# A change to a kernel

A Trainium2 kernel in Tile for eight cores. Each change is traced through the code before it is run; then its result is given, and at the end why.

## The inputs

From the reference program:

~~~python
D_MODEL = 1024
BATCH = 1
SEQ = 512
DEPTH = 2
RET_HEADS = 4
RET_QK_W = D_MODEL // 2
RET_V_W = D_MODEL
RET_QK_DIM = RET_QK_W // RET_HEADS
RET_V_DIM = RET_V_W // RET_HEADS
RET_CHUNK = 128
ROPE_BASE = 10000.0
SB_HEADS = 8
SB_W = D_MODEL // 2
SB_HEAD_DIM = SB_W // SB_HEADS
SB_BLOCK = 128
SSM_W = D_MODEL // 2
SSM_GROUP = 16
SSM_GROUPS = SSM_W // SSM_GROUP
SSM_STATE = 64
DT_MIN = 1e-3
DT_MAX = 1e-1
EPS = 1e-6
IN_SIZES = (RET_QK_W, RET_QK_W, RET_V_W, RET_V_W,
            SB_W, SB_W, SB_W, SB_W,
            SSM_W, SSM_W,
            D_MODEL, D_MODEL, D_MODEL)
IN_W = sum(IN_SIZES)
kernel_name = "hybrid_retention_stickbreak_s5_gated"
F32 = jnp.float32
_drawn_inputs = setup_float32
def setup_float32(seed: int = 0) -> dict:
    key = jax.random.key(0)
    ks = jax.random.split(key, 24)
    L = DEPTH
    def nrm(k, shape, std):
        return jax.random.normal(k, shape, F32) * std
    def gain(k, shape):
        return 1.0 + 0.05 * jax.random.normal(k, shape, F32)
    n_idx = jnp.arange(SSM_STATE, dtype=F32)
    a_re = -0.5 + 0.01 * jax.random.normal(ks[8], (L, SSM_GROUPS, SSM_STATE), F32)
    a_im = math.pi * n_idx + 0.01 * jax.random.normal(ks[9], (L, SSM_GROUPS, SSM_STATE), F32)
    log_dt = jax.random.uniform(ks[10], (L, SSM_GROUPS), F32, math.log(DT_MIN), math.log(DT_MAX))
    return {
        "x": jax.random.normal(ks[0], (BATCH, SEQ, D_MODEL), F32),
        "norm_g": gain(ks[1], (L, D_MODEL)),
        "w_in": nrm(ks[2], (L, D_MODEL, IN_W), D_MODEL ** -0.5),
        "ret_q_norm": gain(ks[3], (L, RET_QK_DIM)),
        "ret_k_norm": gain(ks[4], (L, RET_QK_DIM)),
        "ret_out_norm": gain(ks[5], (L, RET_V_W)),
        "sb_q_norm": gain(ks[6], (L, SB_HEAD_DIM)),
        "sb_k_norm": gain(ks[7], (L, SB_HEAD_DIM)),
        "ssm_a_re": a_re,
        "ssm_a_im": a_im,
        "ssm_log_dt": log_dt,
        "ssm_b_re": nrm(ks[11], (L, SSM_GROUPS, SSM_STATE, SSM_GROUP), (2 * SSM_GROUP) ** -0.5),
        "ssm_b_im": nrm(ks[12], (L, SSM_GROUPS, SSM_STATE, SSM_GROUP), (2 * SSM_GROUP) ** -0.5),
        "ssm_c_re": nrm(ks[13], (L, SSM_GROUPS, SSM_GROUP, SSM_STATE), SSM_STATE ** -0.5),
        "ssm_c_im": nrm(ks[14], (L, SSM_GROUPS, SSM_GROUP, SSM_STATE), SSM_STATE ** -0.5),
        "ssm_d": nrm(ks[15], (L, SSM_W), 1.0),
        "ssm_w_glu": nrm(ks[16], (L, SSM_W, SSM_W), SSM_W ** -0.5),
        "ssm_b_glu": nrm(ks[17], (L, SSM_W), 0.01),
        "proj_a": nrm(ks[18], (L, RET_V_W, D_MODEL), RET_V_W ** -0.5),
        "proj_b": nrm(ks[19], (L, SB_W, D_MODEL), SB_W ** -0.5),
        "proj_c": nrm(ks[20], (L, SSM_W, D_MODEL), SSM_W ** -0.5),
        "w_out": nrm(ks[21], (L, D_MODEL, D_MODEL), D_MODEL ** -0.5),
    }
def setup_float32(seed=0):
    import zlib
    import numpy as np
    out = dict(_drawn_inputs(seed))
    spreads = {}
    factors = {'ret_q_norm': 2.697,
     'sb_q_norm': 8.0,
     'sb_k_norm': 7.893,
     'ssm_a_re': 64.0,
     'ssm_a_im': 34.568,
     'ssm_log_dt': 35.36,
     'ssm_b_re': 49.016,
     'ssm_b_im': 48.352,
     'ssm_c_re': 48.824,
     'ssm_c_im': 49.096,
     'ssm_b_glu': 61.674}
    for name, (base, spread) in spreads.items():
        noise = np.random.default_rng([zlib.crc32(name.encode()), seed]).standard_normal(out[name].shape)
        drawn = base * np.exp(spread * noise) if base else spread * noise
        out[name] = __import__('jax').numpy.asarray(drawn.astype(out[name].dtype))
    for name, factor in factors.items():
        out[name] = (out[name] * factor).astype(out[name].dtype)
    return out
def setup_inputs():
    return {k: jnp.asarray(v).astype(jnp.bfloat16) for k, v in setup_float32(0).items()}
~~~

## The kernel

This version passes the check below. Parts that the changes do not touch are left out, as marked.

~~~python
import math
from contextlib import ExitStack
import ml_dtypes
import numpy as np
import concourse.bass as bass
from concourse import mybir
F32 = mybir.dt.float32
BF = mybir.dt.bfloat16
I32 = mybir.dt.int32
AF = mybir.ActivationFunctionType
OP = mybir.AluOpType
EPS = 1e-6
RG = [list(range(8))]
EIGHT = ("core_a", "core_b", "hbm")
S = 512
MAGIC = 12582912.0
TWO_PI = 6.283185
def input_shard_spec():
    return {
        "ssm_a_re": (None, EIGHT, None),
        "ssm_a_im": (None, EIGHT, None),
        "ssm_log_dt": (None, EIGHT),
        "ssm_b_re": (None, EIGHT, None, None),
        "ssm_b_im": (None, EIGHT, None, None),
        "ssm_c_re": (None, EIGHT, None, None),
        "ssm_c_im": (None, EIGHT, None, None),
        "ssm_d": (None, EIGHT),
        "ret_out_norm": (None, EIGHT),
    }
def _bf(a):
    return np.ascontiguousarray(np.asarray(a, np.float64).astype(np.float32).astype(ml_dtypes.bfloat16))
# ... lines 32 to 41 left out
    kd = np.exp(-lg[:, None] * (np.arange(S)[None, :] + 1)) * 128.0 ** -0.5
    kd = kd.reshape(4, 4, 128).transpose(0, 2, 1)
# ... lines 44 to 72 left out
def kernel(tc, ins, outs):
    nc = tc.nc
    V, A, PE, G = nc.vector, nc.scalar, nc.tensor, nc.gpsimd
    cst = _constants()
    dr = {k: nc.inline_tensor(v, name="cst_" + k) for k, v in cst.items()}
    ORDERED = {mybir.EngineType.SP, mybir.EngineType.PE, mybir.EngineType.Activation, mybir.EngineType.DVE, mybir.EngineType.Pool}
# ... lines 79 to 84 left out
    ):
        def psum(name):
            return pp.tile([128, 512], F32, tag="p", name=name)
        def psumb(name):
            return pp.tile([128, 1024], BF, tag="p", name=name)
        DEP = mybir.DependencyInfo(mybir.DependencyClass.Sync, mybir.DependencyReason.DATA)
        chain = []
        depth = [4]
        def after(ins, on):
            tc.add_manual_dep(ins.ins, on.ins.name, DEP, reason="pacing")
        def ld(out, in_, gate=None, paced=True):
            i = nc.sync.dma_start(out=out, in_=in_)
            if gate is not None:
                after(i, gate)
            if paced and len(chain) >= depth[0]:
                after(i, chain[-depth[0]])
            chain.append(i)
            return i
        xf = wp.tile([128, 4, 1024], BF, tag="w_o", name="xf")
        xin = ins["x"][0].rearrange("(b p) c -> b p c", p=128)
        mats = cp.tile([128, 9, 128], BF, name="mats")
        mview = dr["mats"][:, :].rearrange("p (n c) -> p n c", c=128)
        ident, n1024, n128, n256, blk, pm, tri, mones, ident2 = (mats[:, i, :] for i in range(9))
        vg = cp.tile([16, 128], BF, name="vg")
# ... lines 109 to 115 left out
        iot = cp.tile([128, 208], F32, name="iot")
        nc.sync.dma_start(out=iot[:], in_=dr["iot"][:, :])
        vt = cp.tile([64, 128], BF, name="vt")
        V.memset(vt[:], 0.0)
        ldt = cp.tile([1, 8], BF, name="ldt")
        one_row = cp.tile([1, 128], BF, name="one_row")
# ... lines 122 to 134 left out
        bn = cp.tile([128, 2, 8, 16], BF, name="bn")
        cn = cp.tile([64, 2, 2, 2, 64], BF, name="cn")
        def load_params():
            for ri, nm in enumerate(("re", "im")):
                for d in range(2):
                    ld(bn[64 * d:64 * d + 64, ri], ins["ssm_b_" + nm][:, :, :, :].rearrange("l g p m -> p (l g) m"))
                ld(cn[:, :, ri, 0, :], ins["ssm_c_" + nm][:, :, :, :].rearrange("l g m p -> (g m) l p"))
        diag = iot[:, 144:208]
        cosk = cp.tile([128, 2, 512], BF, name="cosk")
        cosq = cp.tile([128, 2, 512], BF, name="cosq")
        kd = cp.tile([128, 4], F32, name="kd")
        xr = cp.tile([64, 1024], BF, name="xr")
        def load_win(l, parts, gate=None, paced=True):
            w = win[l]
            def sec(t, c0, off, n):
                ld(t[:, :, c0:c0 + n], ins["w_in"][l, :, bass.ds(off, n)].rearrange("(k p) c -> p k c", p=128), gate, paced)
            def til(nm, n):
                w[nm] = wp.tile([128, 8, n], BF, name=f"w_{nm}{l}", tag=f"w_{nm}" + ("" if nm == "g" else str(l)))
                return w[nm]
# ... lines 154 to 178 left out
        def load_late(l, sec, til):
            sec(til("rz", 128), 0, pid * 128 + 2048, 128)
            if l == 0:
                ld(xr[:], ins["x"][0, bass.ds(pid * 64, 64), :])
            sec(til("g", 384), 0, pid * 384 + 6144, 384)
            sec(til("sz", 64), 0, pid * 64 + 4608, 64)
        def load_proj(l, parts=("glu", "b", "c", "a", "o"), w=None, gate=None):
            w = {} if w is None else w
            for nm, src, n in (("glu", "ssm_w_glu", 512), ("b", "proj_b", 1024), ("c", "proj_c", 1024), ("a", "proj_a", 1024), ("o", "w_out", 1024)):
                if nm not in parts:
                    continue
                if nm in "ao":
                    w[nm] = wp.tile([128, 8, 1024], BF, tag="w_" + nm, name="w_" + nm)
# ... lines 192 to 194 left out
                else:
                    w[nm] = wp.tile([128, 4, n], BF, tag="w_" + nm, name="w_" + nm)
# ... lines 197 to 201 left out
        def permute_glu(w):
            w["glup"] = wp.tile([128, 4, 512], BF, tag="w_glup", name="w_glup")
            for k in range(4):
                G.tensor_copy(w["glup"][:, k].rearrange("p (o r q) -> p o r q", o=4, q=16), w["glu"][:, k].rearrange("p (r o q) -> p o r q", o=4, q=16))
# ... lines 206 to 209 left out
        EXPLN = "natural_log_exp_and_others"
        SILU = "silu_and_others"
        A.preload_act_table_set(EXPLN)
        one = iot[:, 78:79]
        eps = cp.tile([128, 1], F32, name="eps")
        V.memset(eps[:], EPS)
        def rsqrt(out, in_):
            n = out.shape[0]
            A.activation(out, in_, AF.Ln, bias=eps[0:n])
            A.activation(out, out, AF.Exp, scale=-0.5)
        def T(shape, name, dt=F32):
            return cp.tile(shape, dt, name=name)
        cols = cp.tile([128, 64], F32, name="cols")
        dt_ = T([128, 8], "dt")
        ar, ai = T([128, 8, 9], "ar"), T([128, 8, 9], "ai")
        rsc = T([128, 2, 4, 64], "rsc")
        rho = T([128, 4], "rho")
        bbr, bbi = T([128, 8, 16], "bbr"), T([128, 8, 16], "bbi")
        cT = T([128, 2, 2, 64], "cT", BF)
        cTn = T([128, 2, 64], "cTn", BF)
        u = T([128, 8, 64], "u", BF)
        KD = T([128, 8, 64], "KD", BF)
        DD = T([128, 64], "DD", BF)
        CO = T([128, 2, 8, 2, 64], "CO", BF)
        H = T([128, 2, 2, 65], "H", BF)
        RH = T([128, 2, 2, 64], "RH")
        def load_cols_a():
            V.tensor_copy(vt[32:48, 64:128], vt[32:48, 0:64])
            pva = psumb("pva")
            PE.transpose(pva[:, 0:16], vt[32:48, :], ident[32:48, 32:48])
            A.activation(cols[:, 32:48], pva[:, 0:16], AF.Copy)
        def load_cols():
            pvt = psumb("pvt")
            PE.transpose(pvt[:, 0:32], vt[0:32, :], ident[0:32, 0:32])
            A.activation(cols[:, 0:32], pvt[:, 0:32], AF.Copy)
            A.activation(cols[:, 20:22], pvt[:, 20:22], AF.Copy, scale=0.375)
        def load_dt():
            pld = psum("pld")
            PE.matmul(pld[:, 0:8], lhsT=one_row[:], rhs=ldt[:], start=True, stop=True)
            A.activation(dt_[:], pld[:, 0:8], AF.Exp)
        gcol = cp.tile([128, 16], F32, name="gcol")
        HT0 = sp.tile([128, 8, 512], BF, tag="HT", name="HT0")
        ss = cp.tile([128, 4], F32, name="ss")
        rr = cp.tile([128, 4], F32, name="rr")
        def stat(b):
            jk = wp.tile([128, 1024], F32, tag=("w_b", "w_a")[b % 2], name="jk")
            if b % 2 == 0:
                A.activation(jk[:], xf[:, b], AF.Square, accum_out=ss[:, b:b + 1])
            else:
                V.scalar_tensor_tensor(jk[:], xf[:, b], 1.0, xf[:, b], OP.mult, OP.mult, accum_out=ss[:, b:b + 1])
        def rnorm(b):
            A.activation(rr[:, b:b + 1], ss[:, b:b + 1], AF.Ln, bias=eps[:], scale=1.0 / 1024)
            A.activation(rr[:, b:b + 1], rr[:, b:b + 1], AF.Exp, scale=-0.5)
        def scale(b):
            hr = wp.tile([128, 1024], BF, tag=("w_c", "w_glu", "w_g", "w_glup")[b], name="hr")
            V.tensor_scalar(hr[:], xf[:, b], rr[:, b:b + 1], None, OP.mult)
            return hr
        def tr(hr):
            pt = psumb("pt")
            for ct in range(8):
                PE.transpose(pt[:, ct * 128:(ct + 1) * 128], hr[:, ct * 128:(ct + 1) * 128], ident)
            return pt[:].rearrange("p (c t) -> p c t", t=128)
        def evac(b, pt3, nv):
            if nv:
                V.tensor_mul(HT0[:, 0:nv, b * 128:(b + 1) * 128], pt3[:, 0:nv], gcol[:, 0:nv].unsqueeze(2).to_broadcast([128, nv, 128]))
            for ct in range(nv, 8):
                A.activation(HT0[:, ct, b * 128:(b + 1) * 128], pt3[:, ct], AF.Copy, scale=gcol[:, ct:ct + 1])
        def warm(n, rhs=xf[:, 0, 0:512]):
            pw = psum("pw")
            for i in range(n):
                PE.matmul(pw[:], lhsT=ident, rhs=rhs, start=i == 0, stop=i == n - 1)
        def norm_gather(xh):
            pss = psum("pss")
            xg, sq = [], []
            for h in range(2):
                q_ = sp.tile([128, 4, 64], BF, tag=f"nsq{h}", name="nsq")
                A.activation(q_[:], xh[h][:], AF.Square)
                for ct in range(4):
                    PE.matmul(pss[:, 0:64], lhsT=n1024, rhs=q_[:, ct, :], start=h == 0 and ct == 0, stop=h == 1 and ct == 3)
                g_ = sp.tile([128, 4, 64], F32, tag=("gs", "rb")[h], name="xg")
                V.tensor_mul(g_[:], xh[h][:], gcol[:, 8 + 4 * h:12 + 4 * h].unsqueeze(2).to_broadcast([128, 4, 64]))
                xg.append(g_)
            r = sp.tile([128, 64], F32, tag="nr", name="nr")
            rsqrt(r[:], pss[:, 0:64])
            HT = sp.tile([128, 8, 8, 64], BF, tag="HT", name="HT")
            with tc.collective(replica_groups=RG, shared_outs=[HT[:, 0:4], HT[:, 4:8]], sems=2) as cc:
                hs = sp.tile([128, 8, 64], BF, tag="hs", name="hs")
                for h in range(2):
                    c4 = slice(4 * h, 4 * h + 4)
                    V.tensor_mul(hs[:, c4], xg[h][:], r[:].unsqueeze(1).to_broadcast([128, 4, 64]))
                    cc.remote_dma_broadcast_einops(HT[:, c4], hs[:, c4], remote_sem=cc.sems[h], repeat="R p c f -> S p c R f")
                for h in range(2):
                    cc.wait_inc(cc.sems[h], 16, acquire=[HT[:, 4 * h:4 * h + 4]])
            return HT[:].rearrange("p c r f -> p c (r f)")
        def param_pre():
# ... lines 305 to 308 left out
            def frac(out, in_, tmp):
                G.tensor_scalar(tmp, in_, MAGIC, MAGIC, OP.add, OP.subtract)
                G.tensor_sub(out, in_, tmp)
            f1, ft = T([128, 8], "f1"), T([128, 8], "ft")
            G.tensor_scalar(th[:], th[:], 1.0 / (2 * math.pi), None, OP.mult)
            frac(f1[:], th[:], ft[:])
            ang = T([128, 8, 19], "ang")
# ... lines 316 to 319 left out
            G.tensor_scalar(ang[:, :, 9:18], ang[:, :, 0:9], 0.25, None, OP.add)
            G.tensor_scalar(ang[:, :, 18:19], f1[:].unsqueeze(2), 0.5, None, OP.mult)
            angt = T([128, 8, 19], "angt")
            frac(ang[:], ang[:], angt[:])
            fs, xs = T([128, 4], "fs"), T([128, 4], "xs")
            for o, src in ((fs, f1), (xs, xx)):
                s4 = src[:].rearrange("p (a d) -> p a d", d=2)
                G.tensor_scalar(o[:], s4[:, :, 0], iot[:, 73:74], None, OP.mult)
                G.tensor_scalar(ft[:, 0:4], s4[:, :, 1], iot[:, 74:75], None, OP.mult)
                G.tensor_add(o[:], o[:], ft[:, 0:4])
            G.tensor_add(mg[:], mg[:], iot[:, 80:88].unsqueeze(2).to_broadcast([128, 8, 9]))
            return xx, xs, fs, ang, mg
        def param_rot(xx, xs, fs, ang, mg):
            rot = sp.tile([128, 2, 4, 64], F32, tag="pa2", name="rot")
            rott = sp.tile([128, 2, 4, 64], F32, tag="pa1", name="rott")
            iotk = iot[:, 9:73].unsqueeze(1).to_broadcast([128, 4, 64])
            V.tensor_mul(rot[:, 0], fs[:].unsqueeze(2).to_broadcast([128, 4, 64]), iotk)
            V.tensor_scalar(rot[:, 1], rot[:, 0], 0.25, None, OP.add)
            V.tensor_scalar(rott[:], rot[:], MAGIC, MAGIC, OP.add, OP.subtract)
            V.tensor_sub(rot[:], rot[:], rott[:])
            return xx, xs, ang, rot, mg
        def param_act(mid, xx, xs, ang, rot, mg):
            A.preload_act_table_set(SILU)
            tau = T([128, 8], "tau")
            A.activation(tau[:], xx[:], AF.Tanh, scale=0.5)
            sc = T([128, 8, 19], "sc")
            A.activation(sc[:], ang[:], AF.Sin, scale=TWO_PI)
            A.activation(rsc[:], rot[:], AF.Sin, scale=TWO_PI)
            mid()
            A.preload_act_table_set(EXPLN)
            A.activation(mg[:], mg[:], AF.Exp)
            A.activation(rho[:], xs[:], AF.Exp, scale=8.0)
            return xx, tau, sc, mg
        def param_inv():
            are, aim = cols[:, 32:40], cols[:, 40:48]
            t1, t2, t3 = T([128, 8], "t1"), T([128, 8], "t2"), T([128, 8], "t3")
            V.tensor_mul(t1[:], are, are)
            V.tensor_mul(t2[:], aim, aim)
            V.tensor_add(t3[:], t1[:], t2[:])
            V.reciprocal(t3[:], t3[:])
            return t1, t2, t3
        def param_post(inv, xx, tau, sc, mg):
            are, aim = cols[:, 32:40], cols[:, 40:48]
            t1, t2, t3 = inv
            em, e2, msk, den = T([128, 8], "em"), T([128, 8], "e2"), T([128, 8], "msk"), T([128, 8], "den")
            V.tensor_scalar(den[:], tau[:], -1.0, 1.0, OP.mult, OP.add)
            V.tensor_mul(msk[:], xx[:], xx[:])
            V.tensor_scalar(den[:], den[:], 0.05, None, OP.max)
# ... lines 368 to 371 left out
            V.tensor_mul(s2[:], sc[:, :, 18], sc[:, :, 18])
            V.scalar_tensor_tensor(em[:], tau[:], 2.0, den[:], OP.mult, OP.mult)
            V.tensor_scalar(e2[:], mg[:, :, 1], 1.0, None, OP.subtract)
            V.tensor_mul(ar[:], mg[:], sc[:, :, 9:18])
# ... lines 376 to 379 left out
            V.tensor_mul(t1[:], ai[:, :, 1], aim)
            V.scalar_tensor_tensor(nre[:], s2[:], -2.0, nr[:], OP.mult, OP.add)
            V.tensor_mul(t2[:], ai[:, :, 1], are)
            cr, ci = T([128, 8], "cr"), T([128, 8], "ci")
# ... lines 384 to 390 left out
        def param_bb(l, cr, ci):
            ls = slice(4 * l, 4 * l + 4)
            u1, u2 = T([128, 4, 16], f"u1{l}"), T([128, 4, 16], f"u2{l}")
            br, bi = bn[:, 0, ls], bn[:, 1, ls]
            crb = cr[:, ls].unsqueeze(2).to_broadcast([128, 4, 16])
            cib = ci[:, ls].unsqueeze(2).to_broadcast([128, 4, 16])
            G.tensor_mul(u1[:], br, crb)
            G.tensor_mul(u2[:], bi, cib)
            G.tensor_sub(bbr[:, ls], u1[:], u2[:])
            G.tensor_mul(u1[:], bi, crb)
            G.tensor_mul(u2[:], br, cib)
            G.tensor_add(bbi[:, ls], u1[:], u2[:])
        def param_c():
            pct = psumb("pct")
            for l in range(2):
                for ri in range(2):
                    PE.transpose(pct[:, (2 * l + ri) * 64:(2 * l + ri + 1) * 64], cn[:, l, ri].rearrange("p d c -> p (d c)"), ident[0:64, 0:64])
            V.tensor_copy(cT[:].rearrange("p a b c -> p (a b c)"), pct[:, 0:256])
            V.tensor_scalar(cTn[:], cT[:, :, 1, :], -1.0, None, OP.mult)
        def cm(l, E, outs, a, b, j0, op):
            ls = slice(4 * l, 4 * l + 4)
            sh = [128, 8, 4, 16]
            t = "ab"[E is G]
            a1 = sp.tile([128, 8, 64], F32, tag="p" + t + "1", name="pa1")
            a2 = sp.tile([128, 8, 64], F32, tag="p" + t + "2", name="pa2")
            for o, (x_, tab) in ((a1, a), (a2, b)):
                E.tensor_mul(o[:].rearrange("p n (g m) -> p n g m", m=16), x_.unsqueeze(1).to_broadcast(sh), tab[:, ls, j0:j0 + 8].rearrange("p g n -> p n g").unsqueeze(3).to_broadcast(sh))
            n = 64 // len(outs)
            for i, o in enumerate(outs):
                E.tensor_tensor(o, a1[:, :, n * i:n * i + n], a2[:, :, n * i:n * i + n], op)
        def param_W(l, ri, E):
            ls = slice(4 * l, 4 * l + 4)
            W = cp.tile([128, 8, 64], BF, name=f"W{ri}{l}", tag=f"W{ri}")
            t0, t1 = (ar, ai) if ri == 0 else (ai, ar)
            cm(l, E, [W[:]], (bbr[:, ls, :], t0), (bbi[:, ls, :], t1), 0, OP.add if ri else OP.subtract)
            return W
        def param_CO(l, ri, E):
            x_, c_i = (t.rearrange("p (g m) -> p g m", m=16) for t in ((cT[:, l, 0], cT[:, l, 1]) if ri == 0 else (cTn[:, l], cT[:, l, 0])))
            t0, t1 = ar, ai
            cm(l, E, [CO[:, ri, :, st, 32 * st:32 * st + 32] for st in range(2)], (x_, t0), (c_i, t1), 1, OP.subtract)
        def param_RH(l):
            for ri in range(2):
                G.tensor_copy(RH[:, ri], rho[:, 2 * l:2 * l + 2].unsqueeze(2).to_broadcast([128, 2, 64]))
            G.memset(RH[:, :, :, 0:1], 0.0)
        def params_mm(l, W):
            GIN = cp.tile([64, 2, 8, 128], BF, name=f"GIN{l}", tag="GIN")
            pg = [psumb("pgin0"), psumb("pgin1")]
            for ri in range(2):
                for n in range(8):
                    PE.transpose(pg[ri][0:64, n * 128:(n + 1) * 128], W[ri][:, n, :], ident)
            pk = psum("pkd")
            for d in range(8):
                PE.matmul(pk[0:64, d * 64:(d + 1) * 64], lhsT=W[0][:, d, :], rhs=cT[:, l, 0, :], start=True, stop=False)
                PE.matmul(pk[0:64, d * 64:(d + 1) * 64], lhsT=W[1][:, d, :], rhs=cTn[:, l, :], start=False, stop=True)
            A.activation(GIN[:, 0].rearrange("p n c -> p (n c)"), pg[0][0:64, :], AF.Copy)
            V.tensor_copy(GIN[:, 1].rearrange("p n c -> p (n c)"), pg[1][0:64, :])
            def kd_():
                V.tensor_mul(KD[0:64], pk[0:64, :].rearrange("p (n c) -> p n c", c=64), diag[0:64].unsqueeze(1).to_broadcast([64, 8, 64]))
                V.tensor_scalar(DD[0:64], ident[0:64, 0:64], cols[0:64, 24 + l:25 + l], None, OP.mult)
            l2 = slice(2 * l, 2 * l + 2)
            return dict(GIN=GIN, kd=kd_, c=rsc[:, 1, l2], s=rsc[:, 0, l2])
        prm = [None, None]
        pvg = psumb("pvg")
        PE.transpose(pvg[:, 0:16], vg[:], ident[0:16, 0:16])
        V.tensor_copy(gcol[:], pvg[:, 0:16])
        stat(0)
        rnorm(0)
        stat(1)
        warm(6)
        hr = [scale(0)]
        rnorm(1)
        load_dt()
        load_cols_a()
# ... lines 464 to 488 left out
        def layer(l, HT, xh):
            w = win[l]
            def proj_steps(nm, c0, n, out):
                def step(ct):
                    return PE.matmul(out, lhsT=w[nm][:, ct, c0:c0 + n], rhs=HT[:, ct, :], start=ct == 0, stop=ct == 7)
                return [lambda ct=ct: step(ct) for ct in range(8)]
            last = []
            def proj(nm, c0, n):
                p = psum("pj_" + nm)
                for f in proj_steps(nm, c0, n, p[0:n, :]):
                    last.append(f())
                return p
            rS = sp.tile([128, 4, 2, 64], BF, tag="rS", name="rS")
            rY = sp.tile([128, 4, 64], BF, tag="rY", name="rY")
            rA = sp.tile([128, 8, 64], BF, tag="rA", name="rA")
            rQ = sp.tile([128, 8, 64], BF, tag="rQ", name="rQ")
            rG = sp.tile([128, 8, 3, 64], BF, tag="rG", name="rG")
            stack = ExitStack()
            cc = stack.enter_context(tc.collective(replica_groups=RG, shared_outs=[rQ[:], rS[:], rY[:], rA[:], rG[:, :, 0:2], rG[:, :, 2:3]], sems=6))
            sA = sp.tile([128, 512], BF, tag="sA", name="sA")
            sQ = sp.tile([128, 512], BF, tag="sQ", name="sQ")
            sY = sp.tile([64, 8, 64], BF, tag="sY", name="sY")
            sS = sp.tile([64, 8, 2, 64], BF, tag="sS", name="sS")
            sG = sp.tile([128, 3, 512], BF, tag="sG", name="sG")
            sq = sp.tile([128, 512], BF, tag="sq", name="sq")
            kn = sp.tile([64, 512], BF, tag="kn", name="kn")
            gq = sp.tile([128, 1], F32, tag="gq", name="gq")
            qn = sp.tile([64, 512], BF, tag="qn", name="qn")
            rk4 = sp.tile([128, 4], F32, tag="rk4", name="rk4")
            sv = sp.tile([128, 4, 64], BF, tag="sv", name="sv")
            pvs = []
            def values(h):
                pv = psum("pv")
                for b in range(2):
                    tb = 2 * h + b
                    for ct in range(8):
                        PE.matmul(pv[:, b * 192:(b + 1) * 192], lhsT=HT[:, ct, tb * 128:(tb + 1) * 128], rhs=w["v"][:, ct, :], start=ct == 0, stop=ct == 7)
                pvs.append(pv)
            def values_sb(h):
                A.activation(sv[:, 2 * h:2 * h + 2, :], pvs[h][:, 0:384].rearrange("p (b c) -> p b c", b=2)[:, :, 128:192], AF.Copy)
            def qk1(nm, gc, p):
                sq = sp.tile([128, 512], BF, tag="rsq" + nm, name="rsq")
                A.activation(sq[:], p[:], AF.Square)
                g = sp.tile([128, 512], BF, tag="rg" + nm, name="rg")
                A.activation(g[:], p[:], AF.Copy, scale=cols[:, gc:gc + 1])
                return sq, g
            def qk2(nm, g, tab):
                pr = psum("prot")
                PE.matmul(pr[:], lhsT=pm, rhs=g[:], start=True, stop=True)
                a = sp.tile([128, 512], BF, tag="ra", name="ra")
                b = sp.tile([128, 512], BF, tag="rb", name="rb")
                c = sp.tile([128, 512], BF, tag="rc" + nm, name="rc")
                def vec():
                    V.tensor_mul(a[:], g[:], tab[:, 0, :])
                    V.tensor_mul(b[:], pr[:], tab[:, 1, :])
                    V.tensor_add(c[:], a[:], b[:])
                return c, vec
            cz = sp.tile([64, 512], F32, tag="cz", name="cz")
            def ssm_in():
                pcu = proj("cuz", 0, 128)
                A.activation(u[0:64], pcu[0:64, :].rearrange("p (c j) -> p j c", j=8), AF.Copy)
                A.activation(cz[:], pcu[64:128, :], AF.Copy)
            spb, ls, els, pzs, wts, sT = [], [], [], [], [], []
            def sb_scores(i):
                n = 512 - 128 * i
                p = psum("pz")
                PE.matmul(p[:, 0:n], lhsT=kn[:, 128 * i:128 * i + 128], rhs=qn[:, 128 * i:512], start=True, stop=True)
                az = sp.tile([128, n], F32, tag=f"az{i}", name="az")
                V.tensor_scalar(az[:], p[:, 0:n], rk4[:, i:i + 1], 30.0, OP.mult, OP.min)
                ls.append(az)
                pzs.append(p)
            def sb_exp(i):
                el = sp.tile([128, 512 - 128 * i], F32, tag=f"el{i}", name="el")
                A.activation(el[:], ls[i][:], AF.Exp)
                A.activation(el[:], el[:], AF.Ln, bias=one)
                els.append(el)
            def sb_soft(i):
                n = 512 - 128 * i
                s_ = sp.tile([128, n], BF, tag=f"sp{i}", name="spl")
                V.scalar_tensor_tensor(s_[:], pzs[i][:, 0:n], rk4[:, i:i + 1], els[i][:], OP.mult, OP.max)
                G.affine_select(s_[:, 0:128], s_[:, 0:128], [[1, 128]], OP.is_gt, 0.0, base=0, channel_multiplier=-1)
                spb.append(s_)
            def sb_sub(i):
                G.tensor_sub(ls[i][:], ls[i][:], els[i][:])
            def sb_after(i, p):
                n = 512 - 128 * i
                PE.matmul(p[:, 0:n], lhsT=tri, rhs=spb[i][:], start=True, stop=i == 3)
                for j in range(i + 1, 4):
                    PE.matmul(p[:, 128 * (j - i):n], lhsT=mones, rhs=spb[j][:], start=False, stop=j == 3)
            def sb_add(i, p):
                V.tensor_add(ls[i][:], ls[i][:], p[:, 0:512 - 128 * i])
            def sb_weight(i):
                wt = sp.tile([128, 512 - 128 * i], BF, tag=f"sp{i}", name="wt")
                A.activation(wt[:], ls[i][:], AF.Exp)
                G.affine_select(wt[:, 0:128], wt[:, 0:128], [[1, 128]], OP.is_gt, 0.0, base=0, channel_multiplier=-1)
                wts.append(wt)
            def ret_scores():
                for jb in range(4):
                    n = 512 - 128 * jb
                    p = psum("psc")
                    PE.matmul(p[:, 0:n], lhsT=kr[:, jb * 128:(jb + 1) * 128], rhs=qr[:, jb * 128:512], start=True, stop=True)
                    s_ = sp.tile([128, n], BF, tag=f"el{jb}", name="sT")
                    A.activation(s_[:], p[:, 0:n], AF.Copy)
                    G.affine_select(s_[:, 0:128], s_[:, 0:128], [[1, 128]], OP.is_ge, 0.0, base=0, channel_multiplier=-1)
                    sT.append(s_)
            qr = sp.tile([128, 512], BF, tag="qr", name="qr")
            v = sp.tile([128, 4, 128], BF, tag="v", name="v")
            def ssm_states():
                pX = [psum("pX0"), psum("pX1")]
                for ri in range(2):
                    for j in range(8):
                        for st in range(2):
                            g2 = slice(32 * st, 32 * st + 32)
                            PE.matmul(pX[st][:, ri * 64:ri * 64 + 64], lhsT=P["GIN"][g2, ri, 7 - j, :], rhs=u[g2, j, :], start=j == 0, stop=j == 7)
                return pX
            def ssm_scan(pX):
                m1 = sp.tile([128, 2, 2, 64], F32, tag="m1", name="m1")
                m2 = sp.tile([128, 2, 2, 64], F32, tag="m2", name="m2")
                Z = sp.tile([128, 2, 2, 64], F32, tag="Z", name="Z")
                gs = sp.tile([128, 2, 2, 64], F32, tag="gs", name="gs")
                for st in range(2):
                    X = pX[st][:, 0:128].rearrange("p (r k) -> p r k", r=2)
                    V.tensor_mul(m1[:, :, st], X, P["c"][:, st].unsqueeze(1).to_broadcast([128, 2, 64]))
                    V.tensor_mul(m2[:, 0, st], X[:, 1], P["s"][:, st])
                    V.tensor_mul(m2[:, 1, st], X[:, 0], P["s"][:, st])
                V.tensor_add(Z[:, 0], m1[:, 0], m2[:, 0])
                V.tensor_sub(Z[:, 1], m1[:, 1], m2[:, 1])
                fl = "p r s k -> p (r s k)"
                V.tensor_tensor_scan(gs[:].rearrange(fl), RH[:].rearrange(fl), Z[:].rearrange(fl), 0.0, OP.mult, OP.add)
                V.tensor_mul(m1[:], gs[:], P["c"].unsqueeze(1).to_broadcast([128, 2, 2, 64]))
                V.tensor_mul(m2[:, 0], gs[:, 1], P["s"])
                V.tensor_mul(m2[:, 1], gs[:, 0], P["s"])
                V.tensor_sub(H[:, 0, :, 1:65], m1[:, 0], m2[:, 0])
                V.tensor_add(H[:, 1, :, 1:65], m1[:, 1], m2[:, 1])
            pqk, prk = psum("pqk"), psum("prk")
            steps_q, steps = proj_steps("sqk", 0, 128, pqk[:]), proj_steps("rk", 0, 128, prk[:])
            first = [f() for f in steps_q[:4]]
# ... lines 626 to 630 left out
            def square_qk():
                A.activation(sq[:], pqk[:], AF.Square)
# ... lines 633 to 639 left out
            A.activation(kn[:], pqk[64:128, :], AF.Copy, scale=cols[64:128, 22 + l:23 + l])
            V.tensor_scalar(gq[0:64], cols[0:64, 22 + l:23 + l], 0.125, None, OP.mult)
            if l == 0:
                pcc = param_post(inv, *pact)
                param_RH(0)
            for f in steps[:4] if l == 0 else steps[4:]:
                f()
            pss = psum("psb")
            pst = psum("pst")
            PE.matmul(pss[0:64, :], lhsT=blk[0:64, 0:64], rhs=sq[0:64, :], start=True, stop=True)
            for i in range(4):
                PE.matmul(pst[:, i:i + 1], lhsT=sq[64:128, i * 128:(i + 1) * 128], rhs=blk[64:128, 64:65], start=True, stop=True)
            if l == 0:
                for f in steps[4:]:
                    f()
            r = sp.tile([64, 512], F32, tag="r", name="r")
            rsqrt(r[:], pss[0:64, :])
            rsqrt(rk4[:], pst[:, 0:4])
            V.scalar_tensor_tensor(qn[:], pqk[0:64, :], gq[0:64], r[:], OP.mult, OP.mult)
            if l == 0:
                param_bb(0, *pcc)
                param_c()
                P = [None, param_W(0, 1, G)]
            sqk, gk = qk1("rk", 18 + l, prk)
            prq = psum("prq")
            steps = proj_steps("rq", 0, 128, prq[:])
            for f in steps:
# ... lines 667 to 669 left out
            for jb in range(4):
                PE.matmul(pst[:, 4 + jb:5 + jb], lhsT=sqk[:, jb * 128:(jb + 1) * 128], rhs=n128[:, 0:1], start=True, stop=True)
            kr, vec_k = qk2("rk", gk, cosk)
            vec_k()
            sqq, gqq = qk1("rq", 16 + l, prq)
            rk = sp.tile([128, 4], F32, tag="rk", name="rk")
            rsqrt(rk[:], pst[:, 4:8])
            qc, vec_q = qk2("rq", gqq, cosq)
            psq = psum("psq")
            PE.matmul(psq[:], lhsT=n128, rhs=sqq[:], start=True, stop=True)
            for i in range(2):
                sb_exp(i)
# ... lines 682 to 687 left out
                sb_sub(i)
            values(1)
            sb_soft(2)
            sb_soft(3)
            if l == 0:
                P[0] = param_W(0, 0, V)
            rq = sp.tile([128, 512], BF, tag="rqn", name="rqn")
            rsqrt(rq[:], psq[:])
            vec_q()
            V.tensor_mul(qr[:], qc[:], rq[:])
            vs = sp.tile([128, 4], F32, tag="vs", name="vs")
            V.tensor_mul(vs[:], rk[:], kd[:])
            for tb in range(4):
                V.tensor_scalar(v[:, tb, :], pvs[tb // 2][:, (tb % 2) * 192:(tb % 2) * 192 + 128], vs[:, tb:tb + 1], None, OP.mult)
            ssm_in()
            values_sb(0)
            values_sb(1)
            if l == 0:
                param_CO(0, 1, G)
                param_CO(0, 0, G)
            pa4 = [psum("paf") for i in range(4)]
            for i in range(4):
                sb_after(i, pa4[i])
            for i in range(2):
                sb_add(i, pa4[i])
            P = params_mm(0, P) if l == 0 else prm[l]
            for i in range(2, 4):
                sb_add(i, pa4[i])
            for i in range(4):
                sb_weight(i)
            ret_scores()
            permute_glu(wpr[l])
            pX = ssm_states()
            ssm_scan(pX)
            if l == 0:
                P["kd"]()
            A.preload_act_table_set(SILU)
            def a2a(i, dst, src, pat):
                cc.remote_dma_broadcast_einops(dst, src, remote_sem=cc.sems[i], rearrange=pat, sizes={"k": 4} if "k" in pat else None)
            kp = "R (k p) S f -> S (R p) k f"
            hp = "R p S f -> S p R f"
            srz = sp.tile([128, 512], F32, tag="srz", name="srz")
            y2 = sp.tile([64, 512], F32, tag="y2", name="y2")
            ssz = sp.tile([64, 512], F32, tag="ssz", name="ssz")
            sqo = sp.tile([128, 512], BF, tag="sq", name="sqo")
            def gate(b, pg=None):
                pg = pg or proj("g", b * 128, 128)
                A.activation(sG[:, b, :], pg[:], AF.Tanh, scale=0.5)
            def ret_out():
                po = psum("po")
                for jb in range(4):
                    PE.matmul(po[:, jb * 128:512], lhsT=v[:, jb, :], rhs=sT[jb][:], start=jb == 0, stop=jb == 3)
                return po
            def ret_square(po):
                A.activation(sqo[:], po[:], AF.Square)
            def ret_send(po):
                V.scalar_tensor_tensor(sA[:], po[:], cols[:, 20 + l:21 + l], srz[:], OP.mult, OP.mult)
                a2a(3, rA[:], sA[:].rearrange("p (s f) -> p s f", f=64), hp)
            def ret_ms():
                pso = psum("pso")
                PE.matmul(pso[:], lhsT=n256, rhs=sqo[:], start=True, stop=True)
                A.activation(sQ[:], pso[:], AF.Copy)
                a2a(0, rQ[:], sQ[:].rearrange("p (s f) -> p s f", f=64), hp)
            def sb_out():
                pyb = psum("pyb")
                for i in range(4):
                    PE.matmul(pyb[0:64, i * 128:512], lhsT=sv[:, i, :], rhs=wts[i][:], start=i == 0, stop=i == 3)
                return pyb
            def sb_send(pyb):
                V.tensor_mul(sY[:].rearrange("p s f -> p (s f)"), pyb[0:64, :], ssz[:])
                a2a(1, rY[:], sY[:], kp)
            def ssm_out():
                py = psum("py")
                psz = psum("psz")
                side = proj_steps("sz", 0, 64, psz[64:128, :])
                side[0]()
                PE.matmul(py[0:64, :], lhsT=DD[:], rhs=u[:].rearrange("p j c -> p (j c)"), start=True, stop=False)
                for d in range(8):
                    if d < 7:
                        side[d + 1]()
                    PE.matmul(py[0:64, d * 64:512], lhsT=KD[:, d, :], rhs=u[:, 0:8 - d, :].rearrange("p j c -> p (j c)"), start=False, stop=False)
                for j in range(8):
                    for ri in range(2):
                        for st in range(2):
                            PE.matmul(py[0:64, j * 64:(j + 1) * 64], lhsT=CO[:, ri, j, st, :], rhs=H[:, ri, st, 0:64], start=False, stop=j == 7 and ri == 1 and st == 1)
                A.activation(y2[:], py[0:64, :], AF.Square)
                A.activation(ssz[:], psz[64:128, :], AF.Silu)
                pys.append(py)
            def ssm_gelu():
                py = pys[0]
                V.tensor_scalar(y2[:], y2[:], 0.044715, 1.0, OP.mult, OP.add)
                V.tensor_mul(y2[:], y2[:], py[0:64, :])
                A.activation(y2[:], y2[:], AF.Tanh, scale=0.7978845608028654)
            pys = []
            def ssm_send():
                py = pys[0]
                V.tensor_scalar(y2[:], y2[:], 1.0, None, OP.add)
                jsc = "p (j s c) -> p j s c"
                V.tensor_mul(sS[:, :, 0, :].rearrange("p s (c j) -> p j s c", j=8), y2[:].rearrange(jsc, j=8, s=8), py[0:64, :].rearrange(jsc, j=8, s=8))
                a2a(2, rS[:].rearrange("p k b f -> p k (b f)"), sS[:].rearrange("p s b f -> p s (b f)"), kp)
            x_ = sp.tile([128, 4, 64], F32, tag="ra", name="rx")
            y_ = sp.tile([128, 4, 64], F32, tag="y1", name="ry")
            t_ = sp.tile([128, 4, 64], F32, tag="rb", name="rt")
            ya = sp.tile([128, 4, 2, 64], BF, tag="ya", name="ya")
            sv2 = rQ[:].rearrange("p (h e) f -> p h e f", e=2)
            ua = rA[:].rearrange("p (h e) f -> p h e f", e=2)
            rn_steps = [
                lambda: V.scalar_tensor_tensor(x_[:], sv2[:, :, 0], EPS, sv2[:, :, 1], OP.add, OP.add),
                lambda: V.tensor_scalar(y_[:].bitcast(I32), x_[:].bitcast(I32), -0.5, 1597463007.0, OP.mult, OP.add),
                lambda: V.tensor_mul(t_[:], y_[:], y_[:]),
                lambda: V.tensor_mul(x_[:], t_[:], x_[:]),
                lambda: V.scalar_tensor_tensor(t_[:], x_[:], -10.0 / 3.0, x_[:], OP.add, OP.mult),
                lambda: V.scalar_tensor_tensor(y_[:], t_[:], 5.0, y_[:], OP.add, OP.mult),
                lambda: V.tensor_mul(ya[:], ua, y_[:].unsqueeze(2).to_broadcast([128, 4, 2, 64])),
            ]
            def rn(n):
                if len(rn_steps) == 7:
                    cc.wait_inc(cc.sems[0], 16, acquire=[rQ[:]])
                    cc.wait_inc(cc.sems[3], 16, acquire=[rA[:]])
                for _ in range(min(n, len(rn_steps))):
                    rn_steps.pop(0)()
            def gate_send(b0, b1, i):
                a2a(i, rG[:, :, b0:b1], sG[:, b0:b1].rearrange("p b (s f) -> p b s f", f=64), "R p b S f -> S p R b f")
# ... lines 811 to 815 left out
            po = ret_out()
            ret_square(po)
            pyb = sb_out()
            ssm_gelu()
            ret_ms()
            gate(1)
            ret_send(po)
            ssm_send()
            sb_send(pyb)
            gate_send(0, 2, 4)
            gate(2)
            gate_send(2, 3, 5)
            rn(7)
            if l == 1:
                xb = sp.tile([128, 8, 64], BF, tag="rgrk", name="xb")
                for h in range(2):
                    G.tensor_copy(xb[:, 4 * h:4 * h + 4], xh[h][:])
            for i, t in ((1, rY[:]), (2, rS[:]), (4, rG[:, :, 0:2]), (5, rG[:, :, 2:3])):
                cc.wait_inc(cc.sems[i], 16, acquire=[t])
            stack.close()
            W = wpr[l]
            gts = rG[:].rearrange("p r b f -> p (r b) f")
            if l == 0:
                param_bb(1, *pcc)
                prm[1] = [param_W(1, 0, G), param_W(1, 1, G)]
            def prj(lhs, rhs, nk, p, c0, c1):
                for ct in range(c0, c1):
                    for k in range(nk):
                        PE.matmul(p[:, (ct - c0) * 64:(ct - c0 + 1) * 64], lhsT=lhs[:, k, ct * 128:(ct + 1) * 128], rhs=rhs[:, k, :], start=k == 0, stop=k == nk - 1)
            def gated(m, b, c0, p):
                n = m.shape[1]
                V.scalar_tensor_tensor(m, gts[:, 8 * b + c0:8 * b + c0 + n], 1.0, p[:, 0:64 * n].rearrange("p (c f) -> p c f", f=64), OP.add, OP.mult)
            def glu():
                pgl = psum("pgl")
                for o in range(4):
                    for k in range(4):
                        i = PE.matmul(pgl[:, o * 64:(o + 1) * 64], lhsT=W["glup"][:, k, o * 128:(o + 1) * 128], rhs=rS[:, k, 0, :], start=k == 0, stop=k == 3)
                        last.append(i)
                ym = sp.tile([128, 4, 64], F32, tag="y1", name="ym")
                gl = sp.tile([128, 4, 64], F32, tag="az2", name="gl")
                bgl = cols[:, 4 * l:4 * l + 4].unsqueeze(2).to_broadcast([128, 4, 64])
                V.scalar_tensor_tensor(gl[:], pgl[:, 0:256].rearrange("p (o f) -> p o f", f=64), 0.5, bgl, OP.mult, OP.add)
                V.scalar_tensor_tensor(ym[:], rS[:, :, 0, :], 0.25, rS[:, :, 1, :], OP.mult, OP.mult)
                A.activation(gl[:], gl[:], AF.Tanh, scale=0.5)
                if l == 0:
                    A.preload_act_table_set(EXPLN)
                yc = sp.tile([128, 4, 64], BF, tag="yc", name="yc")
                V.scalar_tensor_tensor(yc[:], gl[:], 1.0, ym[:], OP.add, OP.mult)
                return yc
            ya8 = ya[:].rearrange("p h e f -> p (h e) f")
            mb = sp.tile([128, 8, 64], F32, tag="srz", name="mb")
            ma = sp.tile([128, 8, 64], F32, tag="y2", name="ma")
            last.clear()
            yc = glu()
            if l == 0:
                depth[0] = 4
                load_win(1, 0, gate=last[0])
                load_win(1, 1)
            for h in range(2):
                pb = psum("pb")
                prj(W["b"], rY[:], 4, pb, 4 * h, 4 * h + 4)
                gated(mb[:, 4 * h:4 * h + 4], 1, 4 * h, pb)
            for h in range(2):
                pa = psum("pa")
                c4 = slice(4 * h, 4 * h + 4)
                prj(W["a"], ya8, 8, pa, 4 * h, 4 * h + 4)
                gated(ma[:, c4], 0, 4 * h, pa)
                V.tensor_add(ma[:, c4], ma[:, c4], mb[:, c4])
            mh = []
            for h in range(2):
                pc = psum("pc")
                prj(W["c"], yc[:], 4, pc, 4 * h, 4 * h + 4)
                mc = sp.tile([128, 4, 64], F32, tag=("gs", "az1")[h], name="mc")
                gated(mc[:], 2, 4 * h, pc)
                m = sp.tile([128, 4, 64], BF, tag=f"mh{h}", name="mh")
                V.tensor_add(m[:], ma[:, 4 * h:4 * h + 4], mc[:])
                mh.append(m)
            if l == 0:
                ptx = psumb("ptx")
                for ct in range(8):
                    PE.transpose(ptx[:, ct * 64:(ct + 1) * 64], xr[:, ct * 128:(ct + 1) * 128], ident[0:64, 0:64])
                for h in range(2):
                    A.activation(xh[h][:].rearrange("p a b -> p (a b)"), ptx[:, 256 * h:256 * h + 256], AF.Copy)
                px = [psum("px0"), psum("px1")]
                def wo(k, ct):
                    PE.matmul(px[ct // 4][:, (ct % 4) * 64:(ct % 4 + 1) * 64], lhsT=W["o"][:, k, ct * 128:(ct + 1) * 128], rhs=mh[k // 4][:, k % 4, :], start=k == 0 and ct % 4 == 0, stop=k == 7 and ct % 4 == 3)
                for ct in range(8):
                    for k in range(4):
                        wo(k, ct)
                x1 = []
                for h in range(2):
# ... lines 907 to 909 left out
                    t = sp.tile([128, 4, 64], F32, tag=f"x1{h}", name="x1")
                    V.scalar_tensor_tensor(t[:], px[h][:, 0:256].rearrange("p (c f) -> p c f", f=64), 0.5, xh[h][:], OP.mult, OP.add)
                    x1.append(t)
                return x1
            pf = [[psum("pf") for c in range(2)] for h in range(2)]
            for k in range(4):
                for h in range(2):
                    PE.matmul(pf[h][k // 2][64 * h:64 * h + 64, (k % 2) * 128:(k % 2 + 1) * 128], lhsT=xb[:, 4 * h + k, :], rhs=ident2, start=k % 2 == 0, stop=False)
            oa = sp.tile([128, 2, 8, 256], BF, tag="HT", name="oa")
            with tc.collective(replica_groups=RG, shared_outs=[oa[:, 0], oa[:, 1]], sems=2) as cc:
                for half, c in ((0, 0), (0, 1), (1, 0), (1, 1)):
                    for k in range(4 * half, 4 * half + 4):
                        for h in range(2):
                            PE.matmul(pf[h][c][64 * h:64 * h + 64, 0:256], lhsT=mh[half][:, k % 4, :], rhs=W["o"][:, k, 512 * h + 256 * c:512 * h + 256 * c + 256], start=False, stop=k == 7)
                    if half == 0:
                        continue
                    ob = sp.tile([128, 256], BF, tag=("sQ", "sA")[c], name="ob")
                    A.activation(ob[0:64, :], pf[0][c][0:64, 0:256], AF.Copy, scale=0.5)
                    V.tensor_scalar(ob[64:128, :], pf[1][c][64:128, 0:256], 0.5, None, OP.mult)
                    cc.remote_dma_broadcast_einops(oa[:, c], ob[:], remote_sem=cc.sems[c], repeat="R p f -> S p R f")
                ov = outs[0][0].rearrange("(r q) (h c f) -> h c q r f", r=8, h=2, c=2)
                for c in range(2):
                    cc.wait_inc(cc.sems[c], 16, acquire=[oa[:, c]])
                    nc.sync.dma_start(out=ov[0, c], in_=oa[0:64, c])
                    nc.scalar.dma_start(out=ov[1, c], in_=oa[64:128, c])
        load_win(0, 1)
        wpr[0] = load_proj(0)
        xh = [sp.tile([128, 4, 64], F32, tag=f"xT{h}", name="xT") for h in range(2)]
        x1 = layer(0, HT0, xh)
        HT1 = norm_gather(x1)
        prm[1] = params_mm(1, prm[1])
        prm[1]["kd"]()
        warm(6, mats[:, 0:4].rearrange("p n c -> p (n c)"))
        param_CO(1, 0, G)
        param_CO(1, 1, G)
        param_RH(1)
        layer(1, HT1, x1)
~~~

## The check

Each version is built for the chip and then run in the instruction-level simulator with its race detector on. The run must end, and the outputs must be finite and agree with the reference within bounds. A version can fail by a data race, a semaphore race, a deadlock, NaN or inf, wrong values, a read of memory that it has not written, or a refusal by the build. The simulator fills memory that was never written with NaN and refuses most reads of bytes that still belong to an earlier tile. Tile gives a tile its slot at its first write; tiles of one tag take their slots in the order in which the code first writes them, while other ready work may be reordered; a deadlock over slots is found when the kernel is built. The race detector takes semaphore waits and drains, with what follows from them, as order. Queue order serves between TensorE's matmuls and transposes, except in the row-tile case below; on another engine it does not order a compute instruction's write after an earlier compute instruction's read, whatever the distance. It also counts as data races, when nothing orders them, two engines on one PSUM bank and 32-partition quadrant, reads included; two matmuls from different row tiles of one tiling mode into one bank and quadrant; and two Pool instructions in which different Q7 cores both read or both write the same 16 partitions, the cores being counted from each operand's start partition. A wait on an engine's compute instruction covers its earlier compute instructions. Most reads of SBUF or PSUM bytes last written under another tensor's name are refused, padding included.

## Change 1, to the kernel above

~~~diff
--- before.py
+++ after.py
@@ -438,17 +438,19 @@
             for ri in range(2):
                 for n in range(8):
                     PE.transpose(pg[ri][0:64, n * 128:(n + 1) * 128], W[ri][:, n, :], ident)
-            pk = psum("pkd")
-            for d in range(8):
-                PE.matmul(pk[0:64, d * 64:(d + 1) * 64], lhsT=W[0][:, d, :], rhs=cT[:, l, 0, :], start=True, stop=False)
-                PE.matmul(pk[0:64, d * 64:(d + 1) * 64], lhsT=W[1][:, d, :], rhs=cTn[:, l, :], start=False, stop=True)
             A.activation(GIN[:, 0].rearrange("p n c -> p (n c)"), pg[0][0:64, :], AF.Copy)
             V.tensor_copy(GIN[:, 1].rearrange("p n c -> p (n c)"), pg[1][0:64, :])
-            def kd_():
+            def kd_mm():
+                pk = psum("pkd")
+                for d in range(8):
+                    PE.matmul(pk[0:64, d * 64:(d + 1) * 64], lhsT=W[0][:, d, :], rhs=cT[:, l, 0, :], start=True, stop=False)
+                    PE.matmul(pk[0:64, d * 64:(d + 1) * 64], lhsT=W[1][:, d, :], rhs=cTn[:, l, :], start=False, stop=True)
+                return pk
+            def kd_(pk):
                 V.tensor_mul(KD[0:64], pk[0:64, :].rearrange("p (n c) -> p n c", c=64), diag[0:64].unsqueeze(1).to_broadcast([64, 8, 64]))
                 V.tensor_scalar(DD[0:64], ident[0:64, 0:64], cols[0:64, 24 + l:25 + l], None, OP.mult)
             l2 = slice(2 * l, 2 * l + 2)
-            return dict(GIN=GIN, kd=kd_, c=rsc[:, 1, l2], s=rsc[:, 0, l2])
+            return dict(GIN=GIN, kd_mm=kd_mm, kd=kd_, c=rsc[:, 1, l2], s=rsc[:, 0, l2])
         prm = [None, None]
         pvg = psumb("pvg")
         PE.transpose(pvg[:, 0:16], vg[:], ident[0:16, 0:16])
@@ -697,8 +699,6 @@
             V.tensor_mul(qr[:], qc[:], rq[:])
             vs = sp.tile([128, 4], F32, tag="vs", name="vs")
             V.tensor_mul(vs[:], rk[:], kd[:])
-            for tb in range(4):
-                V.tensor_scalar(v[:, tb, :], pvs[tb // 2][:, (tb % 2) * 192:(tb % 2) * 192 + 128], vs[:, tb:tb + 1], None, OP.mult)
             ssm_in()
             values_sb(0)
             values_sb(1)
@@ -713,14 +713,18 @@
             P = params_mm(0, P) if l == 0 else prm[l]
             for i in range(2, 4):
                 sb_add(i, pa4[i])
+            for tb in range(4):
+                V.tensor_scalar(v[:, tb, :], pvs[tb // 2][:, (tb % 2) * 192:(tb % 2) * 192 + 128], vs[:, tb:tb + 1], None, OP.mult)
             for i in range(4):
                 sb_weight(i)
+            pX = ssm_states()
+            if l == 0:
+                pkd = P["kd_mm"]()
             ret_scores()
             permute_glu(wpr[l])
-            pX = ssm_states()
             ssm_scan(pX)
             if l == 0:
-                P["kd"]()
+                P["kd"](pkd)
             A.preload_act_table_set(SILU)
             def a2a(i, dst, src, pat):
                 cc.remote_dma_broadcast_einops(dst, src, remote_sem=cc.sems[i], rearrange=pat, sizes={"k": 4} if "k" in pat else None)
@@ -825,7 +829,7 @@
             gate_send(0, 2, 4)
             gate(2)
             gate_send(2, 3, 5)
-            rn(7)
+            rn(6)
             if l == 1:
                 xb = sp.tile([128, 8, 64], BF, tag="rgrk", name="xb")
                 for h in range(2):
@@ -851,12 +855,13 @@
                     for k in range(4):
                         i = PE.matmul(pgl[:, o * 64:(o + 1) * 64], lhsT=W["glup"][:, k, o * 128:(o + 1) * 128], rhs=rS[:, k, 0, :], start=k == 0, stop=k == 3)
                         last.append(i)
-                ym = sp.tile([128, 4, 64], F32, tag="y1", name="ym")
+                ym = sp.tile([128, 4, 64], F32, tag="Z", name="ym")
                 gl = sp.tile([128, 4, 64], F32, tag="az2", name="gl")
                 bgl = cols[:, 4 * l:4 * l + 4].unsqueeze(2).to_broadcast([128, 4, 64])
                 V.scalar_tensor_tensor(gl[:], pgl[:, 0:256].rearrange("p (o f) -> p o f", f=64), 0.5, bgl, OP.mult, OP.add)
                 V.scalar_tensor_tensor(ym[:], rS[:, :, 0, :], 0.25, rS[:, :, 1, :], OP.mult, OP.mult)
                 A.activation(gl[:], gl[:], AF.Tanh, scale=0.5)
+                rn(1)
                 if l == 0:
                     A.preload_act_table_set(EXPLN)
                 yc = sp.tile([128, 4, 64], BF, tag="yc", name="yc")
@@ -876,19 +881,20 @@
                 prj(W["b"], rY[:], 4, pb, 4 * h, 4 * h + 4)
                 gated(mb[:, 4 * h:4 * h + 4], 1, 4 * h, pb)
             for h in range(2):
+                pc = psum("pc")
+                c4 = slice(4 * h, 4 * h + 4)
+                prj(W["c"], yc[:], 4, pc, 4 * h, 4 * h + 4)
+                mc = sp.tile([128, 4, 64], F32, tag=("gs", "az1")[h], name="mc")
+                gated(mc[:], 2, 4 * h, pc)
+                V.tensor_add(mb[:, c4], mb[:, c4], mc[:])
+            mh = []
+            for h in range(2):
                 pa = psum("pa")
                 c4 = slice(4 * h, 4 * h + 4)
                 prj(W["a"], ya8, 8, pa, 4 * h, 4 * h + 4)
                 gated(ma[:, c4], 0, 4 * h, pa)
-                V.tensor_add(ma[:, c4], ma[:, c4], mb[:, c4])
-            mh = []
-            for h in range(2):
-                pc = psum("pc")
-                prj(W["c"], yc[:], 4, pc, 4 * h, 4 * h + 4)
-                mc = sp.tile([128, 4, 64], F32, tag=("gs", "az1")[h], name="mc")
-                gated(mc[:], 2, 4 * h, pc)
                 m = sp.tile([128, 4, 64], BF, tag=f"mh{h}", name="mh")
-                V.tensor_add(m[:], ma[:, 4 * h:4 * h + 4], mc[:])
+                V.tensor_add(m[:], ma[:, c4], mb[:, c4])
                 mh.append(m)
             if l == 0:
                 ptx = psumb("ptx")
@@ -938,7 +944,7 @@
         x1 = layer(0, HT0, xh)
         HT1 = norm_gather(x1)
         prm[1] = params_mm(1, prm[1])
-        prm[1]["kd"]()
+        prm[1]["kd"](prm[1]["kd_mm"]())
         warm(6, mats[:, 0:4].rearrange("p n c -> p (n c)"))
         param_CO(1, 0, G)
         param_CO(1, 1, G)
~~~

### Trace

1. The diff, in order.
- `params_mm`: the 16 `pkd` matmuls move into `kd_mm()`, which returns `pk`. `kd_` takes `pk` as an argument, and the dict gains `kd_mm`. One PSUM slot of tag "p" is taken later.
- `layer`: the four `v[:, tb, :]` scalings (V, reading `pvs`) move below `sb_add(3)`.
- `ssm_states()` and, for l == 0, `kd_mm` move ahead of `ret_scores()` on PE.
- `rn(7)` becomes `rn(6)`, and `rn(1)` is called inside `glu`. `ym` changes tag from "y1" to "Z".
- The gated sum becomes b, then c added in place into `mb`, then a. `mc`, `pc`, `pa`, `ma` and `mh` are reordered.
- The tail calls `prm[1]["kd"](prm[1]["kd_mm"]())`.
- Partly or wholly left out: `_constants`, `load_proj`, `load_win`, `param_post`, `param_pre`, the pool opening, and lines 626-639, 667-669, 682-687, 811-815. Nothing below guesses at them.

2. Names. `kd_mm` closes over `W`, the list passed as `P`. Rebinding the outer `P` to the dict does not alter that list. By the call, `W[1]` comes from `param_W(0, 1, G)` and `W[0]` from `param_W(0, 0, V)`. `pkd` is set and used under the same `l == 0`. For l = 1, `params_mm(1, prm[1])` receives the list before `prm[1]` becomes the dict.

3. Is W overwritten before the later `kd_mm` reads it? Tags `W0` and `W1` are next written by `param_W(1, ...)`, after `stack.close()` in layer 0. Those writes follow the kd matmuls in code, and the slot release depends on every accessor, the matmuls included. `cT` and `cTn` are not rewritten.

4. The kd accumulation. For each d, a `start=True` matmul is followed directly by `start=False` into the same 64 columns. The Trainium skill's PSUM page says that `first_mm` clears bits over the bank, not data. Group d is complete before group d+1 clears its bits, for d = 0 and d = 4 alike. Nothing else writes that bank.

5. Can PSUM slots form a cycle now that `pvs[0]` and `pvs[1]` live longer? PSUM has eight banks per partition, and each tile fills one; the pool's `bufs` is unseen. For l = 0 after `values(1)`, PE writes `pcu`, four `paf`, `pgin0` and `pgin1`. `pcu` is freed by the two A copies in `ssm_in`, which wait only on PE. Without any `paf` release, the live tiles would be 2 `pvs` + 4 `paf` + 2 `pgin` = 8. The old code had 4 + 2 + 1 (`pkd`) = 7 of these.

6. Is that eighth slot a trap? V's order is `sb_add(0)`, `sb_add(1)`, the GIN copy from `pg[1]`, `sb_add(2)`, `sb_add(3)`, and then the v scalings. The first two adds precede the GIN copy and need only `paf0`, `paf1` and `ls`, so they free two slots before V needs `pgin1`. With those released, the live tiles are `pvs` 2, `paf2`, `paf3` and two `pgin`, which is 6. The v scalings wait on `vs` and `pvs`, both ready. No PE tile needed before them waits on the scalings, since slots are taken from a free pool. Even without the two releases the set fits in eight.

7. The next tiles are `pX0` and `pX1`: 6 + 2 = 8 at worst. `sb_add(2)`, `sb_add(3)` and the scalings do not read pX, so V drains them. `pkd` can take the slot of `pgin0`, which A frees in the GIN copy ahead of `sb_weight`. Then `psc` comes four times, each freed by its A copy. Held meanwhile are pX0, pX1 and `pkd`, until `ssm_scan` and `kd`. Three held leave five for `psc`. In layer 1 there is no `pgin` or `pkd`: 2 + 4 + 2 = 8, and the adds drain.

8. `ssm_states` ahead of `ret_scores`: are its operands ready? `GIN` is written by A and V inside `params_mm`, earlier in code and waiting only on the transposes. `u[0:64]` comes from `ssm_in`. For l = 1, both precede it too. Row tiles: st = 0 reads partitions 0-31 into `pX[0]`, and st = 1 reads 32-63 into `pX[1]`. Two live tiles never share a bank, so two row tiles do not meet in one bank. A bank passed on from or to another tile is released only after its V or A reader.

9. A and V on `pvs`: `values_sb` on A now reads it before V's scalings. Two engines on one bank are a hazard on the chip, but Tile tracks this per tensor and bank and orders the pair. The `tensor_scalar` still has one PSUM input and a [128, 1] scalar. `v` is first read in `ret_out`, after the new write.

10. Cycle through A or G? `sb_weight(i)` reads `ls[i]` after `sb_add(i)`, which precedes the scalings on V. `ret_scores` writes `sT` into tag `el{jb}`. The `els` readers, `sb_soft` on V and `sb_sub` on G, are earlier. Nothing there waits on pX's consumer.

11. `rn(6)`: `len(rn_steps) == 7` holds, so both waits, `sems[0]` and `sems[3]` to 16, run inside the collective and acquire `rQ` and `rA`. Six steps pop. In `glu`, the length is 1, so the waits are not repeated, and step seven multiplies `ua` by `y_` into `ya`.

12. Is `rA` still valid after `stack.close()`? It was acquired by its wait, as were `rS`, `rY` and `rG`, which `glu` and `gated` read after the close. The next writer under tag `rA` is layer 1's collective, and the tile's release includes the new late read. Layer 1's collective is also entered after `norm_gather`, whose data depend on that read through `ya`, `pa` and `x1`.

13. `y_` against `ym`: with the old tag, `ym` would compete with the still-live `y_`. The new tag "Z" holds `Z`, [128, 2, 2, 64] F32, 1024 bytes per partition. `ym`, [128, 4, 64] F32, is also 1024, so there is no growth. `Z`'s last reader is `tensor_tensor_scan`, long before. Layer 1's `Z` is written after layer 0's `yc` has read `ym`. `ya` is written in `glu`, and `prj(W["a"], ya8, ...)` comes later.

14. The gated sum for h = 0 and h = 1: `mb[:, c4]` gets b, then `mb + mc` with identical in and out slices, then `ma` gets a, and `mh = ma + mb`. The first value, (b + c) + a in F32, differs from the old order only by rounding. Block indices 1, 2, 0 match b, c, a. `c4` is set in both loops before use. `mh` is appended in order h = 0, 1.

15. Tags: `mc` takes "gs" and "az1" after `ssm_scan` and `sb_weight` have read them. `ma` takes "y2" after `ssm_send`. PSUM tiles `pb`, `pc`, `pa` are each freed by `gated` before heavy reuse. `yc` is needed by PE earlier, and its inputs (Tanh on A, `ym` on V) do not wait on `pb` or `pa`.

16. Weighing: no fault was followed to a failure. The riskiest change is the longer life of `pvs` across the `pgin` and `pX` slots. It is closed by `sb_add(i, pa4[i])` for i = 0 and 1 standing before `params_mm` on V, with the scalings before `ssm_scan`. The remaining doubt is the unseen pool size and the left-out lines. The forecast is a pass.

Verdict before the run: it passes the check (chance of passing: 91 in 100).

### Result

The version passed the check.

## Why change 1 passed

A near version deadlocked:

~~~text
concourse.bass_interp.DeadlockException: Deadlock detected!
Tile ym_987 (needed by I-990, InstTensorScalarPtr from kernel.py::862) is waiting for a slot of tag 'y1' of pool 'work' (bufs=1); all of that tag's slots are held by ry_812.
If the tiles on a line above must be live at the same time, raise bufs= for their tag or give some of them another tag.
Core 0, ins I-992, InstTensorTensor from kernel.py::805 deadlocked waiting for instruction I-990, InstTensorScalarPtr from kernel.py::862 to start in instruction I-992
Core 0, ins I-995, InstTensorScalarPtr from kernel.py::868 deadlocked waiting for instruction I-990, InstTensorScalarPtr from kernel.py::862 to complete in instruction I-995
[cut]
~~~

From that version to this one:

~~~diff
--- before.py
+++ after.py
@@ -856,5 +856,5 @@
                         i = PE.matmul(pgl[:, o * 64:(o + 1) * 64], lhsT=W["glup"][:, k, o * 128:(o + 1) * 128], rhs=rS[:, k, 0, :], start=k == 0, stop=k == 3)
                         last.append(i)
-                ym = sp.tile([128, 4, 64], F32, tag="y1", name="ym")
+                ym = sp.tile([128, 4, 64], F32, tag="Z", name="ym")
                 gl = sp.tile([128, 4, 64], F32, tag="az2", name="gl")
                 bgl = cols[:, 4 * l:4 * l + 4].unsqueeze(2).to_broadcast([128, 4, 64])
~~~

The place that could most easily have broken is the life of `y_`. `rn(6)` now leaves the last step, `V.tensor_mul(ya[:], ua, y_[:]...)`, to `rn(1)` inside `glu`, after `ym` has been written. `ry` holds tag "y1" until that multiply has read it. In the kernel before the change, `rn(7)` had finished with `y_` before `glu` began, so `ym` could share "y1".

The near version kept `tag="y1"` for `ym`. Its message says that `ym_987`, needed by I-990, waits for a slot of 'y1' with bufs=1, held by `ry_812`, and that I-992, the TensorTensor, waits for I-990 to start. By the code, I-992 is the delayed multiply, `ry`'s last reader, which V issues after the write of `ym`. Each waits for the other. I-995, likely the `yc` instruction that reads `ym`, hangs behind them.

`ym = sp.tile([128, 4, 64], F32, tag="Z", name="ym")` cuts the cycle. `Z` was last read by `V.tensor_tensor_scan`, well before `glu`, and both tiles take 1024 bytes per partition. The rule, a tile waits until a slot of its tag is released, comes from the message.

On a chip. No chip run of this version is shown, and a pass in the simulator leaves that open.

The trace in hindsight. The forecast was right. Step 13 decided it: it named the clash of `ym` with the still-live `y_` and the free "Z" slot of 1024 bytes, and the near run confirms that clash. Step 8 is false where it says a bank "is released only after its V or A reader": `pw` in `warm` has no reader at all, so its release follows its matmuls. Step 12 is false where it lets `glu` and `gated` read `rY`: `glu` reads `rS`, `gated` reads `rG`, and `rY` is read by `prj(W["b"], rY[:], ...)`. Step 1 is false where it has the `pkd` matmuls move ahead of `ret_scores()`: inside `params_mm` they already stood ahead of it, and the change moves them later, behind `ssm_states()`. Step 16 ranks "the longer life of `pvs`" as riskiest; the near run shows the "y1" life was a risk that does break. The pass settles the doubt over the unseen PSUM pool size and the slot order of steps 5 to 7. Steps 5, 6, 7 and 10 rested on left-out lines, and step 11 too, since an earlier `rn` call could stand there.

To carry over. When a change delays the last read of a tile past the first write of another tile of the same tag on the same engine, check that tag's `bufs` and give the later tile a tag whose last reader is already done.
